# A change to a kernel

A Trainium2 kernel in Tile. Each change is traced through the code before it is run; then its result is given, and at the end why.

## The inputs

From the reference program:

~~~python
D_MODEL = 1024
BATCH = 1
SEQ = 512
DEPTH = 1
SB_HEADS = 8
SB_HEAD_DIM = 64
SB_WIDTH = SB_HEADS * SB_HEAD_DIM
Q_BLOCK = 128
CONV_GROUPS = 8
CONV_GROUP_DIM = 64
CONV_WIDTH = CONV_GROUPS * CONV_GROUP_DIM
CONV_KSIZE = 3
N_BRANCHES = 2
N_GROUPS = 4
EXPERTS_PER_GROUP = 8
N_EXPERTS = N_GROUPS * EXPERTS_PER_GROUP
TOP_K_IN_GROUP = 2
D_EXPERT = 256
NORM_EPS = 1e-6
IN_SIZES = (SB_WIDTH, SB_WIDTH, SB_WIDTH, CONV_WIDTH, CONV_WIDTH, CONV_WIDTH, D_MODEL, D_MODEL)
IN_PROJ_WIDTH = sum(IN_SIZES)
IN_SPLITS = tuple(int(s) for s in np.cumsum(IN_SIZES)[:-1])
GRID_W = 64
CTX_LEN = 256
EPS = 1e-6
N_HEADS = 8
N_KV_HEADS = 2
HEAD_DIM = 64
AXIS_ROPE_DIM = HEAD_DIM // 2
ROPE_THETA = 10000.0
HY_DIM = D_MODEL // 2
HY_ORDER = 2
HY_SHORT = 3
HY_EMB_BANDS = 16
HY_EMB_DIM = 1 + 2 * HY_EMB_BANDS
HY_FFN = 64
HY_FAST_DECAY = 0.3
HY_SLOW_DECAY = 1.5
HY_TARGET = 1e-2
Q_DIM = N_HEADS * HEAD_DIM
KV_DIM = N_KV_HEADS * HEAD_DIM
HY_COLS = (HY_ORDER + 1) * HY_DIM
def setup_inputs(seed=0):
    out = dict(first_inputs(seed))
    for name, value in second_inputs(seed + 1).items():
        if name != "x":
            out[name + "_2"] = value
    return out
def setup_inputs(seed=0):
    import zlib
    import numpy as np
    out = dict(_drawn_inputs(seed))
    spreads = {}
    factors = {'k_norm_g': 3.023,
     'b_router_group': 3.774,
     'b_router_expert': 2.779,
     'ctx_2': 3.385,
     'ada_b_2': 2.683,
     'norm_mix_g_2': 6.455,
     'norm_ffn_g_2': 28.336,
     'q_norm_g_2': 36.821,
     'k_norm_g_2': 38.227,
     'hy_conv_b_2': 6.514,
     'hf_b1_2': 7.449,
     'hf_b2_2': 6.213,
     'hf_b3_2': 4.853,
     'hf_freq_2': 8.0,
     'final_norm_g_2': 7.887}
    for name, (base, spread) in spreads.items():
        noise = np.random.default_rng([zlib.crc32(name.encode()), seed]).standard_normal(out[name].shape)
        drawn = base * np.exp(spread * noise) if base else spread * noise
        out[name] = __import__('jax').numpy.asarray(drawn.astype(out[name].dtype))
    for name, factor in factors.items():
        out[name] = (out[name] * factor).astype(out[name].dtype)
    return out
~~~

## The kernel

This version passes the check below. Parts that the changes do not touch are left out, as marked.

~~~python
import math
from contextlib import ExitStack
import numpy as np
import concourse.bass as bass
import concourse.tile as tile
from concourse import mybir
from concourse.masks import make_identity
F32 = mybir.dt.float32
F32R = mybir.dt.float32r
BF = mybir.dt.bfloat16
F16 = mybir.dt.float16
I32 = mybir.dt.int32
# ... lines 13 to 18 left out
D = 1024
# ... lines 20 to 34 left out
class Emit:
# ... lines 36 to 39 left out
    def dma(self, out, in_):
        return self.nc.sync.dma_start(out=out, in_=in_)
# ... lines 42 to 47 left out
    def split(self, hi, lo, src, eng=None):
        nc = self.nc
        nc.scalar.activation(hi, src, AF.Copy)
        (eng or nc.vector).tensor_tensor(lo, src, f32(hi), op=ALU.subtract)
    def wload(self, ap, pool=None, eng=None):
        w = (pool or self.wraw).tile([128, 1024], F32, name="wraw")
# ... lines 54 to 58 left out
        hi = self.whi.tile([128, 1024], F32R, name="whi")
        lo = self.wlo.tile([128, 1024], F32R, name="wlo")
        self.split(hi[:, :n], lo[:, :n], v, eng)
        return hi, lo
# ... lines 63 to 70 left out
        return self.ps2.tile([128, 512], F32, name="acc")
# ... lines 72 to 94 left out
    def x_tile(self):
        xp = self.xes.enter_context(self.tc.tile_pool(name="xp", bufs=1, side="right"))
        self.x = xp.tile([128, NT, D], F32, name="x_tok")
    def setup(self, es):
# ... lines 99 to 101 left out
        self.ps2 = es.enter_context(tc.tile_pool(name="ps2", bufs=2, space=PSUM))
        self.wraw = es.enter_context(tc.tile_pool(name="wraw", bufs=4))
        self.whi = es.enter_context(tc.tile_pool(name="whi", bufs=3))
        self.wlo = es.enter_context(tc.tile_pool(name="wlo", bufs=3))
# ... lines 106 to 158 left out
    def block1(self, es0):
# ... lines 160 to 163 left out
        with ExitStack() as es:
# ... lines 165 to 169 left out
            with ExitStack() as e2:
                at = e2.enter_context(tc.tile_pool(name="at", bufs=2))
# ... lines 172 to 182 left out
                def v_prep(c):
                    r = at.tile([128, 1280], F32, name="sg") if c < 2 else at.tile([128, 1284], F32, name="sn", bufs=SNB)
                    self.dma(r[:, :D], A["xT"][c])
                    raws.append(r)
                    for kk in range(2):
                        k = 2 * c + kk
                        h = r[:, kk * S:kk * S + S]
                        nc.scalar.activation(xh[:, k], h, AF.Copy, scale=gx[k])
                        nc.vector.scalar_tensor_tensor(xl[:, k], h, gx[k], f32(xh[:, k]), op0=ALU.mult, op1=ALU.subtract)
                    vw.append(self.wload(A["w1v"][c]))
# ... lines 193 to 226 left out
                em.close()
# ... lines 228 to 231 left out
                for t in range(NT):
                    p3 = pv[t].rearrange("p (h d) -> p h d", h=8)
                    nc.scalar.activation(vhl[:, t, :, 0:64], p3, AF.Copy, scale=rstd[:, t:t + 1])
                    nc.vector.scalar_tensor_tensor(vhl[:, t, :, 64:128], p3, rstd[:, t:t + 1], f32(vhl[:, t, :, 0:64]),
                                                   op0=ALU.mult, op1=ALU.subtract)
                nc.scalar.activation(vf, pv[0].rearrange("p (h d) -> p h d", h=8), AF.Copy, scale=rstd[:, 0:1])
# ... lines 238 to 244 left out
                def conv_tile(j):
# ... lines 246 to 255 left out
                    nc.scalar.activation(y, cu[:, :S], AF.Copy, scale=w[2])
# ... lines 257 to 273 left out
                def attn_head(p, par, qk):
# ... lines 275 to 292 left out
                    nc.scalar.activation(f[:, :1280], pz[:, :1280], AF.Sigmoid, scale=-1.0)
# ... lines 294 to 335 left out
                    of = at.tile([128, S], F32, name="of")
# ... lines 337 to 346 left out
            fill = Fill(self.ada(self.mes.enter_context(tc.tile_pool(name="ap", bufs=2, side="right"))))
            mg = self.mes.enter_context(tc.tile_pool(name="mg", bufs=1, side="right"))
            mh = mg.tile([128, KD, S], F32R, name="mh")
            ml = mg.tile([128, KD, S], F32R, name="ml")
            with ExitStack() as e2:
                self.banks(e2, 6)
                m2 = e2.enter_context(tc.tile_pool(name="mg2", bufs=2))
                for m in range(KD):
                    g = []
                    for i in range(2):
# ... lines 357 to 359 left out
                        g.append(s)
# ... lines 361 to 371 left out
    def out_proj(self, wd, mh, ml, tiles, gate=None, pool=None, fill=None):
# ... lines 373 to 393 left out
    def out_proj_tiles(self, wd, mh, ml, gate, pool, wpool):
# ... lines 395 to 411 left out
        for c in range(4):
            if c < 2:
                r = self.wraw.tile([128, 1024], F32, name="wraw")
# ... lines 415 to 419 left out
            ws.append(w)
# ... lines 421 to 428 left out
    def moe(self, fill):
# ... lines 430 to 436 left out
        with ExitStack() as es:
# ... lines 438 to 465 left out
            with ExitStack() as e2:
                r2 = e2.enter_context(tc.tile_pool(name="r2", bufs=2))
                mh, ml, ada = self.merged
                gb = r2.tile([128, D], F32, name="gb", bufs=1)
                self.dma(gb, A["g_ffn1"].to_broadcast([128, D]))
# ... lines 471 to 480 left out
                self.mes.close()
# ... lines 482 to 486 left out
                def row(t):
                    h2[t] = r2.tile([128, D], F32, name="h2", bufs=3)
                    stt(h2[t], self.x[:, t], rs[t // m][:, t % m:t % m + 1], gb, op0=ALU.mult, op1=ALU.mult)
                    self.store(h2d[t * 128:(t + 1) * 128, :], h2[t])
                def logits(t):
                    hT = []
                    for kk in range(2):
# ... lines 494 to 497 left out
                        hT.append(r2.tile([128, 512], F32, name="h2T", bufs=3))
# ... lines 499 to 621 left out
            def eload(ap):
                ne[0] += 1
                w = (we if ne[0] % 4 else self.wraw).tile([128, 1024], F32, name="wraw")
# ... lines 625 to 672 left out
            gw = T([NT], "gw")
            red(gw, ex, axis=AX.X, op=ALU.add)
            nc.vector.reciprocal(gw, gw)
# ... lines 676 to 681 left out
            tt(wt[:, 0], s2, gw, op=ALU.mult)
# ... lines 683 to 726 left out
            gs = [[eload(yt[t, c]) for c in range(2)] for t in range(NT)]
            ac, ve = nc.scalar.activation, nc.vector
            self.pes = ExitStack()
            self.xn = self.pes.enter_context(tc.tile_pool(name="xnp", bufs=1, side="right")).tile([128, NT, D], F32, name="xn4")
# ... lines 731 to 735 left out
            def add(t, c):
                stt(self.x[:, t], gs[t][c], wt[:, c, t:t + 1], self.x[:, t], op0=ALU.mult, op1=ALU.add)
# ... lines 738 to 761 left out
            ac(self.xn[:, 0], self.x[:, 0], AF.Copy, scale=ra[:, 0:1])
            ts(self.xn[:, 1], self.x[:, 1], ra[:, 1:2], None, op0=ALU.mult)
            next(B_), next(B_)
            ac(self.xn[:, 2], self.x[:, 2], AF.Copy, scale=ra[:, 2:3])
            rb = next(B_)
            ts(self.xn[:, 3], self.x[:, 3], rb, None, op0=ALU.mult)
    def ada(self, wpool):
# ... lines 769 to 775 left out
        for n in range(12):
# ... lines 777 to 781 left out
            for c in range(4):
                w = wpool.tile([128, 1024], F32, name="aw", bufs=3)
                self.dma(w, A["wada"][4 * n + c])
                for kk in range(2):
                    k = 2 * c + kk
                    for i in who:
# ... lines 788 to 793 left out
                        elif k == ADAP[0]:
                            nc.scalar.activation(acp[i], v, AF.Copy, scale=s_)
                        else:
                            t = wpool.tile([128, 512], F32, name="adt", bufs=1)
                            nc.scalar.activation(t, v, AF.Copy, scale=s_)
# ... lines 799 to 815 left out
    def modulated_T(self, xs, n, rstd, a, b, hh, hl, pool):
        nc = self.nc
        xn = pool.tile([128, n, D], F32, name="xn")
        for t in range(n):
            nc.scalar.activation(xn[:, t], xs(t), AF.Copy, scale=rstd[t])
        for k in range(KD):
# ... lines 822 to 825 left out
            if n == 4 and k % 2:
                nc.scalar.activation(f, p[:, :128 * n], AF.Identity, scale=a[:, k:k + 1], bias=b[:, k:k + 1])
# ... lines 828 to 831 left out
    def modulated_tile(self, t, rstd, a, b, hh, hl, pool, xn):
        nc = self.nc
        c = slice(t * 128, t * 128 + 128)
        nc.scalar.activation(xn, self.x[:, t], AF.Copy, scale=rstd)
        for kk in range(0, KD, 4):
            p = self.bank()
            f = pool.tile([128, 512], F32, name="hf", bufs=2)
            for k in range(4):
                o = slice(k * 128, k * 128 + 128)
                nc.tensor.transpose(p[:, o], xn[:, (kk + k) * 128:(kk + k) * 128 + 128], self.ident)
                if k % 2:
                    nc.scalar.activation(f[:, o], p[:, o], AF.Identity, scale=a[:, kk + k:kk + k + 1],
# ... lines 844 to 881 left out
    def dft_consts(self, pool, n):
        w = self.wraw.tile([128, 1024], F32, name="wraw")
# ... lines 884 to 905 left out
    def fold(self, sm, df, lo, up, i, eng=None):
        if i == 0:
            (eng or self.nc.vector).tensor_tensor(sm, lo, up, op=ALU.add)
            (eng or self.nc.vector).tensor_tensor(df, lo, up, op=ALU.subtract)
        else:
            stt = self.nc.vector.scalar_tensor_tensor
            stt(sm, lo, self.notlast[:, 0:1], up, op0=ALU.mult, op1=ALU.add)
            stt(df, up, self.notlast[:, 1:2], lo, op0=ALU.mult, op1=ALU.add)
# ... lines 914 to 927 left out
    def load_decay(self):
        n = self.ndecay = getattr(self, "ndecay", -1) + 1
        if n < 8:
            d = self.fpool.tile([128, 512], F32, name="fdec", bufs=2)
            self.dma(d, self.A["decay"][:, 2 * (n % 2) + n // 2 % 2])
            self.decays.append(d)
# ... lines 934 to 952 left out
    def filters(self, pool, psum):
# ... lines 954 to 962 left out
        for o in range(2):
# ... lines 964 to 967 left out
            for i in range(2):
                d = []
                for u in range(2):
# ... lines 971 to 1000 left out
                    d.append((sm, d1))
                    yield
                for j in range(2):
                    lo, up = d[0][j], d[1][j]
                    ab, ab2 = t512("fab"), t512("fab2")
                    self.fold(ab, ab2, lo, up, i)
# ... lines 1007 to 1037 left out
    def fillers(self):
# ... lines 1039 to 1043 left out
        self.filter_loads(fl.enter_context(tc.tile_pool(name="fl", bufs=1, side="right")))
        with ExitStack() as es:
            pool = es.enter_context(tc.tile_pool(name="fc", bufs=1, side="right"))
            yield from self.context(pool)
        with fl, ExitStack() as es:
            pool = es.enter_context(tc.tile_pool(name="ff", bufs=1, side="right"))
            psum = es.enter_context(tc.tile_pool(name="ffp", bufs=1, space=PSUM, side="right"))
            yield from self.filters(pool, psum)
    def block2(self, es0):
# ... lines 1053 to 1056 left out
        with ExitStack() as es:
# ... lines 1058 to 1069 left out
            with ExitStack() as e2:
# ... lines 1071 to 1073 left out
                def value(k):
# ... lines 1075 to 1079 left out
                    if k % 2:
                        nc.scalar.activation(f, p, AF.Identity, scale=sc, bias=bi)
                    else:
                        nc.scalar.activation(hh[:, k], p, AF.Identity, scale=sc, bias=bi)
# ... lines 1084 to 1093 left out
            self.man.close()
            self.pes.close()
            xd = tc.dram_tile([S, D], F32, name="xd2")
            self.store(xd.rearrange("(t p) d -> p t d", p=128), self.x)
            self.xes.close()
            with ExitStack() as e2:
                self.banks(e2, 6)
                ph = e2.enter_context(tc.tile_pool(name="hy", bufs=1))
                pw = e2.enter_context(tc.tile_pool(name="hyw", bufs=2))
# ... lines 1103 to 1108 left out
                for e in range(2):
                    w = self.wraw.tile([128, 1024], F32, name="wraw")
                    self.dma(w, A["dft"][e])
                    self.split(dh[:, e], dl[:, e], w, nc.gpsimd)
                for g in range(3):
                    ts_ = []
                    for j in range(4):
# ... lines 1116 to 1119 left out
                        nc.scalar.activation(o, p, AF.Identity, scale=w[1], bias=w[3])
                        stt(o[:, 0:S - 1], p[:, 1:S], w[0], o[:, 0:S - 1], op0=ALU.mult, op1=ALU.add)
                        stt(o[:, 1:S], p[:, 0:S - 1], w[2], o[:, 1:S], op0=ALU.mult, op1=ALU.add)
                        if g < 2:
                            f = pw.tile([128, S], F32, name="zf", bufs=4)
                            ts_.append(f)
# ... lines 1126 to 1145 left out
                for o in range(2):
# ... lines 1147 to 1172 left out
                    gs = [self.wload(A["idft"][c], eng=nc.gpsimd) for c in range(2)]
                    if o == 0:
                        for i in range(2):
                            P, Q = self.bank(), self.bank()
                            for p, (gh, gl), rows in ((P, gs[0], shared), (Q, gs[1], differ)):
                                for n, k in enumerate(rows):
# ... lines 1179 to 1189 left out
                            lo = pw.tile([128, S], F32, name="y2")
                            up = pw.tile([128, S], F32, name="y1")
                            if i == 0:
                                tt(lo, ps, Q, op=ALU.add)
                                tt(up, ps, Q, op=ALU.subtract)
                            else:
                                stt(lo, ps, self.notlast[:, 0:1], Q, op0=ALU.mult, op1=ALU.add)
                                stt(up, Q, self.notlast[:, 1:2], ps, op0=ALU.mult, op1=ALU.add)
                            tt(lo, lo, x1[:, 2 + i], op=ALU.mult)
                            tt(up, up, x1[:, i], op=ALU.mult)
                            sm = pw.tile([128, S], F32, name="y1")
                            df = pw.tile([128, S], F32, name="y2")
                            self.fold(sm, df, lo, up, i)
                            self.split(vhl[:, 0, i], vhl[:, 1, i], sm)
                            self.split(vhl[:, 0, 2 + i], vhl[:, 1, 2 + i], df)
                    else:
                        po = [self.bank() for _ in range(4)]
                        for c, rows in enumerate((shared, differ)):
                            gh, gl = gs[c]
                            for j in range(4):
                                p = po[j][:, c * 256:c * 256 + 256]
                                r = slice(j * 128, j * 128 + 128)
                                for n, k in enumerate(rows):
# ... lines 1213 to 1236 left out
            with ExitStack() as e2:
                at = e2.enter_context(tc.tile_pool(name="at2", bufs=2))
# ... lines 1239 to 1263 left out
                def q_prep(p_):
# ... lines 1265 to 1268 left out
                    for par in range(2):
# ... lines 1270 to 1272 left out
                        res.append(qs)
# ... lines 1274 to 1316 left out
                def values(h, pr, sm):
# ... lines 1318 to 1328 left out
                    if h % 2 == 0:
                        of.append(at.tile([128, S], F32, name="of2"))
# ... lines 1331 to 1341 left out
                for h in range(8):
                    cur = nxt
                    if h % 2 == 0 and h < 6:
                        nq.append(q_prep(h // 2 + 1))
# ... lines 1346 to 1353 left out
            mg = self.mes.enter_context(tc.tile_pool(name="mg2_", bufs=1, side="right"))
# ... lines 1355 to 1373 left out
                self.merged = mh, ml, g1, mg
    def top16(self, pool, src, n, vals, idx):
        nc = self.nc
        nc.vector.max(vals[:, 0:8], src)
        nc.vector.max_index(idx[:, 0:8], vals[:, 0:8], src)
        w = pool.tile([128, n], F32, name=f"mr{n}")
        nc.vector.match_replace(w, vals[:, 0:8], src, -3.0e38)
        nc.vector.max(vals[:, 8:16], w)
        nc.vector.max_index(idx[:, 8:16], vals[:, 8:16], w)
    def peer(self):
        tc, nc, A = self.tc, self.nc, self.A
        mm = nc.tensor.matmul
        tt, ts, stt = nc.vector.tensor_tensor, nc.vector.tensor_scalar, nc.vector.scalar_tensor_tensor
        red = nc.vector.tensor_reduce
        ND = NT - 1
        TD = 128 * ND
        gd = [tc.dram_tile([ND - 1, 128, 32, 128], F32, name=f"gd{j}") for j in range(4)]
        ad = tc.dram_tile([AHEAD, 128, TD], F32, name="ad")
        xd = tc.dram_tile([S, D], F32, name="xd")
        with ExitStack() as es:
            pp = es.enter_context(tc.tile_pool(name="pp", bufs=1))
            hh = pp.tile([128, KD, S], F32R, name="hph")
            hl = pp.tile([128, KD, S], F32R, name="hpl")
            ht = pp.tile([128, D], F32, name="htok")
            gg = pp.tile([128, 128], F32, name="gg")
            ei = pp.tile([128, 128], I32, name="ei")
            at = pp.tile([128, 128], F32, name="at")
            wt = pp.tile([128, 128], F32, name="wt")
            gy = pp.tile([128, D], F32, name="gy")
            g2 = pp.tile([128, D], F32, name="fg2")
            self.dma(g2, self.mod[0:1, 5 * D:6 * D].to_broadcast([128, D]))
            dn = es.enter_context(tc.tile_pool(name="dn", bufs=2))
            eb = es.enter_context(ExitStack())
            self.banks(eb, 6)
            a, b = self.pa, self.pb
            def u_chunk(c, eng=None):
                wh, wl = self.wload(A["puT"][c], eng=eng)
                p = self.acc()
                for k in range(KD):
                    s_ = slice(k * 128, k * 128 + 128)
                    self.mm3(p[:, :TD], wh[:, s_], wl[:, s_], hh[:, k, :TD], hl[:, k, :TD], k == 0, k == KD - 1)
                g = dn.tile([128, TD], F32, name="ga", bufs=4)
                nc.scalar.activation(g, p[:, :TD], AF.Gelu_apprx_tanh)
                if c < AHEAD:
                    self.dma(ad[c], g)
                    return None
                return g
            def ahead(n, eng=nc.gpsimd):
                for _ in range(n):
                    if nu[0] < AHEAD:
                        u_chunk(nu[0], eng)
                        nu[0] += 1
            nu = [0]
            with ExitStack() as e2s:
                pm = e2s.enter_context(tc.tile_pool(name="pm", bufs=1))
                mh, ml, g1, mg = self.merged
                r1 = pm.tile([128, D], F32, name="r1")
                r2 = pm.tile([128, D], F32, name="r2")
                self.dma(r1, self.mod[0:1, 4 * D:5 * D].to_broadcast([128, D]))
                self.dma(r2, A["g_ffn2"].to_broadcast([128, D]))
                stt(r1, r1, 1.0, r2, op0=ALU.add, op1=ALU.mult)
                self.dma(r2, self.mod[0:1, 3 * D:4 * D].to_broadcast([128, D]))
                proj = self.out_proj_tiles(A["w2o"], mh, ml, g1, mg, pm)
                next(proj)
                for t in range(NT):
                    next(proj, None)
                    xn = pm.tile([128, D], F32, name="xn", bufs=2)
                    ssq = self.small.tile([128, 1], F32, name="ssq1")
                    nc.scalar.activation(xn, self.x[:, t], AF.Square, accum_out=ssq)
                    rstd = self.row_rstd(ssq, 1, "rr1")
                    self.modulated_tile(t, rstd, a, b, hh, hl, pm, xn)
                    if t == ND - 1:
                        ahead(4, None)
                tt(ht, xn, r1, op=ALU.mult)
                tt(ht, ht, r2, op=ALU.add)
            self.store(xd.rearrange("(t p) d -> p t d", p=128), self.x)
            self.mes.close()
            self.xes.close()
            ga = es.enter_context(tc.tile_pool(name="gat", bufs=4, side="right"))
            er = es.enter_context(ExitStack())
# ... lines 1454 to 1460 stand in the diff
                    if i == 256:
                        return
                    ng[0] += 1
                    s = i % 128
                    if i == 128:
                        use(0)
# ... lines 1467 to 1473 stand in the diff
                    use(lag)
            def use(lag):
                while len(rows) > lag:
                    i, r = rows.pop(0)
                    s = i % 128
                    if i < GPOOL:
                        nc.gpsimd.tensor_tensor(r, r, ht, op=ALU.mult)
                        nc.scalar.activation(r, r, AF.Copy, accum_out=at[:, s:s + 1])
                    elif i < 128:
                        stt(r, r, 1.0, ht, op0=ALU.mult, op1=ALU.mult, accum_out=at[:, s:s + 1])
                    elif s == 0:
                        ts(gy, r, wt[:, 0:1], None, op0=ALU.mult)
                    else:
                        stt(gy, r, wt[:, s:s + 1], gy, op0=ALU.mult, op1=ALU.add)
            with ExitStack() as ek:
                pv = ek.enter_context(tc.tile_pool(name="pval", bufs=1))
                slot = pv.tile([128, 3, ND, 128], F32, name="slot")
                i16 = pv.tile([128, 2, 16], F16, name="i16")
                for half in range(2):
                    nc.gpsimd.iota(i16[:, half], pattern=[[1 + 3 * half, 16]], base=0, channel_multiplier=0,
                                   allow_small_or_imprecise_dtypes=True)
                pk = ek.enter_context(tc.tile_pool(name="pk", bufs=2))
                def scores(h):
                    val = pk.tile([128, NT, 2, 16], F32, name="tkv", bufs=3)
                    ixu = pk.tile([128, NT, 2, 16], U32, name="tki", bufs=3)
                    keys = pk.tile([128, 256], F32, name="keys")
                    self.dma(keys, A["pkeys"][h])
                    for half in range(2):
                        wh, wl = self.wload(A["pwq"][2 * h + half], eng=nc.gpsimd if h >= 0 else None)
                        ps = self.acc()
                        for k in range(KD):
                            c = slice(k * 128, k * 128 + 128)
                            self.mm3(ps, wh[:, c], wl[:, c], hh[:, k], hl[:, k], k == 0, k == KD - 1)
                        q = pk.tile([128, S], F32, name="pq")
                        nc.scalar.activation(q, ps, AF.Copy)
                        p3 = self.bank()
                        for t in range(NT):
                            c = slice(t * 128, t * 128 + 128)
                            mm(p3[:, c], lhsT=q[:, c], rhs=keys[:, half * 128:half * 128 + 128], start=True, stop=True)
                        sk = pk.tile([128, NT, 128], F32, name="sk")
                        nc.scalar.activation(sk, p3.rearrange("p (t n) -> p t n", t=NT), AF.Copy)
                        for t in range(NT):
                            self.top16(pk, sk[:, t], 128, val[:, t, half], ixu[:, t, half])
                        ahead(1)
                    return val, ixu
                def best16(h, val, ixu):
                    cand = pk.tile([128, NT, 80], F32, name="cand")
                    for o, i0, ni, nj in BLOCKS:
                        nc.gpsimd.tensor_tensor(
                            cand[:, :, o:o + ni * nj].rearrange("p t (i j) -> p t i j", i=ni),
                            val[:, :, 0, i0:i0 + ni, None].to_broadcast([128, NT, ni, nj]),
                            val[:, :, 1, None, 0:nj].to_broadcast([128, NT, ni, nj]), op=ALU.add)
                    best = pk.tile([128, NT, 16], F32, name="best")
                    pos = pk.tile([128, NT, 16], U32, name="pos")
                    for t in range(NT):
                        self.top16(pk, cand[:, t], 80, best[:, t], pos[:, t])
                    ahead(h % 2)
                    g = pk.tile([128, NT, 16], F32, name="gslot")
                    mx = pk.tile([128, NT], F32, name="bmx")
                    nm = pk.tile([128, NT], F32, name="bnm")
                    nc.scalar.activation(nm, best[:, :, 0], AF.Copy, scale=-1.0)
                    for t in range(NT):
                        nc.scalar.activation(g[:, t], best[:, t], AF.Exp, bias=nm[:, t:t + 1],
                                             accum_out=mx[:, t:t + 1])
                    nc.vector.reciprocal(mx, mx)
                    hs = slice(h * 16, h * 16 + 16)
                    tt(slot[:, 2, :, hs], g[:, :ND], mx[:, :ND, None].to_broadcast([128, ND, 16]), op=ALU.mult)
                    tt(gg[:, hs], g[:, ND], mx[:, ND:NT].to_broadcast([128, 16]), op=ALU.mult)
                    kf = pk.tile([128, NT, 2, 16], F16, name="kfl")
                    nc.scalar.activation(kf, ixu, AF.Copy)
                    u = [pk.tile([128, NT, 16], U32, name=f"pu{i}", bufs=1) for i in range(3)]
                    ts(u[0], pos, 2, 0x3c, op0=ALU.logical_shift_left, op1=ALU.bitwise_and)
                    ts(u[0], u[0], 0x40, None, op0=ALU.bitwise_or)
                    ts(u[1], pos, 4, 7, op0=ALU.logical_shift_right, op1=ALU.bitwise_xor)
                    tt(u[2], u[0], u[1], op=ALU.logical_shift_right)
                    tt(u[1], u[2], u[1], op=ALU.logical_shift_left)
                    tt(u[0], u[0], u[1], op=ALU.bitwise_xor)
                    ts(u[0], u[0], 0x3c, None, op0=ALU.bitwise_and)
                    e = pk.tile([128, 2, NT, 16], F32, name="e12")
                    for half in range(2):
                        pu = pk.tile([128, NT * 16, 2], F16, name=f"pu2{half}")
                        nc.scalar.activation(pu, (u[0] if half else u[2]).rearrange("p t k -> p (t k)")[:, :, None]
                                             .to_broadcast([128, NT * 16, 2]), AF.Copy)
                        eq = pk.tile([128, NT * 16, 16], F16, name="eq", bufs=2)
                        tt(eq.rearrange("p n (i j) -> p n i j", j=2), pu[:, :, None].to_broadcast([128, NT * 16, 8, 2]),
                           i16[:, half].rearrange("p (i j) -> p i j", j=2)[:, None].to_broadcast([128, NT * 16, 8, 2]),
                           op=ALU.is_equal)
                        eq4 = eq.rearrange("p (t k) i -> p t k i", t=NT)
                        tt(eq4, eq4, kf[:, :, half, None, :].to_broadcast([128, NT, 16, 16]), op=ALU.mult)
                        for n in (8, 4):
                            tt(eq[:, :, 0:n], eq[:, :, 0:n], eq[:, :, n:2 * n], op=ALU.add)
                        red(e[:, half].rearrange("p t k -> p (t k)"), eq[:, :, 0:4], axis=AX.X, op=ALU.add)
                    nc.scalar.activation(slot[:, 0:2, :, hs], e[:, :, :ND], AF.Copy)
                    ef = pk.tile([128, 16], F32, name="ef")
                    stt(ef, e[:, 0, ND], 128.0, e[:, 1, ND], op0=ALU.mult, op1=ALU.add)
                    nc.scalar.activation(ei[:, hs], ef, AF.Copy)
                cur = scores(0)
                for h in range(8):
                    nxt = scores(h + 1) if h < 7 else None
                    if h == 7:
                        ahead(TRANS)
                    best16(h, *cur)
                    if h:
                        gather(2)
                    cur = nxt
                for t in range(ND):
                    c = slice(t * 32, t * 32 + 32)
                    p = self.bank()
                    for j in range(3):
                        nc.tensor.transpose(p[:, j * 128:j * 128 + 128], slot[:, j, t], self.ident)
                    v = [p[:, j * 128:j * 128 + 128].rearrange("p (q n) -> p q n", n=4) for j in range(3)]
                    for i in range(2):
                        for j in range(2):
                            nc.scalar.activation(eT[:, c, j, :, i], v[j], AF.Copy)
                        nc.scalar.activation(eT[:, c, 2, :, i], v[2], AF.Copy, scale=WSCALE)
                    for i in range(2):
# ... lines 1590 to 1596 stand in the diff
                i1 = spare[:, 0:128]
                nc.gpsimd.iota(i1, pattern=[[1, 128]], base=0, channel_multiplier=0,
                               allow_small_or_imprecise_dtypes=True)
                ih = spare[:, 128:192].bitcast(F16).rearrange("p (a b) -> p a b", b=2)
                nc.vector.tensor_copy(spare[:, 128:192].bitcast(F16), i1)
                nu0, ng0 = nu[0], ng[0]
                for t in range(ND):
                    for q in range(32):
                        e = eT[:, t * 32 + q].rearrange("p j n i -> p (j n) i")
                        o = p2.tile([128, 8, 64, 2], F16, name="oh", bufs=3)
                        tt(o, ih[:, None].to_broadcast([128, 8, 64, 2]),
                           e[:, 0:8, None].to_broadcast([128, 8, 64, 2]), op=ALU.is_equal)
                        w = p2.tile([128, 8, 64, 2], F16, name="ohw", bufs=3)
                        for j in range(2):
                            tt(w[:, 4 * j:4 * j + 4], o[:, 4:8],
                               e[:, 8 + 4 * j:12 + 4 * j, None].to_broadcast([128, 4, 64, 2]), op=ALU.mult)
                        p = self.bank()
                        for i in range(4):
# ... lines 1615 to 1631 stand in the diff
            TG = TD - 128
            def v_prep(c, g, ah=None, al=None):
                if g is None:
                    g = dn.tile([128, TD], F32, name="ga", bufs=4)
# ... lines 1636 to 1650 stand in the diff
                return c, ah, al, wh, wl
            def v_mm(v, t):
                c, ah, al, wh, wl = v
                s_ = slice(t * 128, t * 128 + 128)
                for n in range(2):
                    o = slice(n * 512, n * 512 + 512)
                    self.mm3(yp[2 * t + n], ah[:, s_], al[:, s_], wh[:, o], wl[:, o], c == 0, c == 127)
            left = 256 - ng[0]
            n0 = int(left * GSHARE)
            em = es.enter_context(ExitStack())
# ... lines 1661 to 1666 stand in the diff
                    v_mm(v, t)
                g = ng_
                if c < AHEAD:
# ... lines 1670 to 1676 stand in the diff
            em.close()
            xl = {}
            for t in [ND] + list(range(ND)):
                xl[t] = self.wraw.tile([128, 1024], F32, name="wraw")
                self.dma(xl[t], xd[t * 128:t * 128 + 128, :])
            def last_norm(t):
                x, o = xl[t], ga.tile([128, D], F32, name="grow")
                ssq = self.small.tile([128, 2], F32, name="ssq2")
                for n in range(2):
                    c = slice(n * 512, n * 512 + 512)
                    tt(o[:, c], yp[2 * t + n] if t < ND else gy[:, c], g2[:, c], op=ALU.mult)
                    tt(x[:, c], x[:, c], o[:, c], op=ALU.add)
                    nc.scalar.activation(o[:, c], x[:, c], AF.Square, accum_out=ssq[:, n:n + 1])
                s_ = self.small.tile([128, 1], F32, name="ssq1")
                tt(s_, ssq[:, 0:1], ssq[:, 1:2], op=ALU.add)
                rstd = self.row_rstd(s_, 1, "rr1")
                for n in range(2):
                    c = slice(n * 512, n * 512 + 512)
                    stt(x[:, c], x[:, c], rstd, ht[:, c], op0=ALU.mult, op1=ALU.mult)
                    self.dma(self.out[t * 128:t * 128 + 128, c], x[:, c])
            last_norm(ND)
            for t in range(ND):
                for v in vl:
                    v_mm(v, t)
                last_norm(t)
    def everything(self):
        tc = self.tc
        with ExitStack() as es:
            self.setup(es)
            self.xes = es.enter_context(ExitStack())
            self.block1(es)
            fill = Fill(self.fillers())
            self.moe(fill)
            fill(None)
            self.block2(es)
            self.peer()
AHEAD = 80
ADAP = (3, 5, 7)
WE = 11
MFILL = 28
RSTEP = 256
SWB, SNB = 1, 2
TRANS = 4
GH = 66
BLOCKS = ((0, 0, 2, 16), (32, 2, 2, 8), (48, 4, 4, 4), (64, 8, 8, 2))
GLAST = 122
GPOOL = 16
GSHARE = 0.34
OVERFLOW = True
FPOOL = False
HE = (lambda n: n.vector, lambda n: n.gpsimd, lambda n: n.vector, lambda n: n.gpsimd)
WSCALE = 2.0 ** 14
EMPTY = 4096
MAGIC = 1.5 * 2.0 ** 23
TWO_PI = (6.28125, 1.9350051879882812e-3, 3.0199159819376e-07)
PI_LO = 3.1415925
V_G1 = 0
V_QG1 = 8
V_KG1 = 9
V_CW = 10
V_QG2 = 22
V_KG2 = 23
V_C = 32
V_CC = 40
V_GM2 = 48
V_GF2 = 56
V_HF = 64
V_HC = 68
NVEC = 116
def mtiles(w):
    k, m = w.shape
    return np.ascontiguousarray(w.reshape(k // 128, 128, m // 128, 128).transpose(2, 1, 0, 3)).reshape(m // 128, 128, k)
def ktiles(w):
    k, m = w.shape
    return np.ascontiguousarray(w.reshape(k // 256, 2, 128, m // 512, 512).transpose(3, 0, 2, 1, 4)).reshape(-1, 128, 1024)
def cols(v):
    return v.reshape(-1, 128).T
def tables():
    tr = np.arange(S)[::-1]
    inv = 10000.0 ** (-np.arange(0, 32, 2) / 32.0)
# ... lines 1757 to 1766 left out
    lo, hi = math.log(1e-2) / 0.3, math.log(1e-2) / 1.5
    dec = np.exp(-t01[:, None] * np.abs(np.linspace(hi, lo, 512)))
# ... lines 1769 to 1870 left out
~~~

## The check

Each version is built for the chip and then run in the instruction-level simulator with its race detector on. The run must end, and the outputs must be finite and agree with the reference within bounds. A version can fail by a data race, a semaphore race, a deadlock, NaN or inf, wrong values, a read of memory that it has not written, or a refusal by the build. The simulator fills memory that was never written with NaN and refuses most reads of bytes that still belong to an earlier tile. Tile gives a tile its slot at its first write; tiles of one tag take their slots in the order in which the code first writes them, while other ready work may be reordered; a deadlock over slots is found when the kernel is built.

## Change 1, to the kernel above

~~~diff
--- before.py
+++ after.py
@@ -1454,7 +1454,7 @@
             er_ = er.enter_context(tc.tile_pool(name="er", bufs=1, side="right"))
             eT = er_.tile([128, TD // 4, 4, 4, 2], F16, name="eT")
             es.enter_context(tc.manual_schedule(engines={mybir.EngineType.Pool}))
-            ng, rows = [0], []
+            ng, rows, more = [0], [], []
             def gather(n, lag=2):
                 for _ in range(n):
                     i = ng[0]
@@ -1467,7 +1467,8 @@
                         self.dma(ht, A["g_fin"].to_broadcast([128, D]))
                         nc.scalar.activation(wt, at, AF.Gelu_apprx_tanh)
                         nc.gpsimd.tensor_tensor(wt, wt, gg, op=ALU.mult)
-                    r = ga.tile([128, D], F32, name="grow")
+                    r = more[0].tile([128, D], F32, name="grow2", bufs=3) if more and (i - more[1]) % 7 < 3 else \
+                        ga.tile([128, D], F32, name="grow")
                     nc.gpsimd.indirect_dma_start(out=r, out_offset=None, in_=A["pu" if i < 128 else "pvr"],
                                                  in_offset=bass.IndirectOffsetOnAxis(ap=ei[:, s:s + 1], axis=0))
                     rows.append((i, r))
@@ -1590,7 +1591,9 @@
                         stt(eT[:, c, 3, :, i], v[2], WSCALE, eT[:, c, 2, :, i], op0=ALU.mult, op1=ALU.subtract)
             ev = es.enter_context(ExitStack())
             pg = ev.enter_context(tc.tile_pool(name="pg", bufs=1))
-            gs = pg.tile([128, 128, 128], F32, name="gs")
+            gb = pg.tile([128, 128 - AHEAD, 128], F32, name="gsb")
+            ga_ = er.enter_context(tc.tile_pool(name="pga", bufs=1, side="right")).tile([128, AHEAD, 128], F32, name="gsa")
+            gsp = (ga_, 0, AHEAD), (gb, AHEAD, 128)
             with ExitStack() as ek:
                 p2 = ek.enter_context(tc.tile_pool(name="pg2", bufs=2))
                 spare = self.wr.rearrange("p k e -> p (k e)")
@@ -1615,17 +1618,20 @@
                             for j in range(2):
                                 mm(p[:, i * 128:i * 128 + 128], lhsT=o[:, i].rearrange("p a b -> p (a b)"),
                                    rhs=w[:, 4 * j + i].rearrange("p a b -> p (a b)"), start=j == 0, stop=j == 1)
-                        nc.scalar.activation(gs[:, :, q * 4:q * 4 + 4], p.rearrange("p (t e) -> p e t", t=4), AF.Copy,
-                                             scale=1.0 / WSCALE)
+                        pe = p.rearrange("p (t e) -> p e t", t=4)
+                        for g_, lo, up in gsp:
+                            nc.scalar.activation(g_[:, :, q * 4:q * 4 + 4], pe[:, lo:up], AF.Copy, scale=1.0 / WSCALE)
                         n = 32 * t + q + 1
                         ahead(nu0 + (AHEAD - nu0) * n // (32 * ND) - nu[0], None)
                         gather(ng0 + GH * n // (32 * ND) - ng[0], 3)
                     if t < ND - 1:
                         for j in range(4):
-                            self.dma(gd[j][t], gs[:, j * 32:j * 32 + 32])
+                            for g_, lo, up in gsp:
+                                lo_, up_ = max(lo, j * 32), min(up, j * 32 + 32)
+                                if lo_ < up_:
+                                    self.dma(gd[j][t][:, lo_ - j * 32:up_ - j * 32], g_[:, lo_ - lo:up_ - lo])
                 ahead(AHEAD)
-            er.close()
-            vs = ev.enter_context(tc.tile_pool(name="vs", bufs=2))
+            vs = None
             eb.close()
             py = es.enter_context(tc.tile_pool(name="py", bufs=1, space=PSUM))
             yp = [py.tile([128, 512], F32, name=f"yp{i}") for i in range(2 * ND)]
@@ -1636,15 +1642,16 @@
                     self.dma(g, ad[c])
                 gw = dn.tile([128, TD], F32, name="gw", bufs=4)
                 self.dma(gw[:, :TG], gd[c // 32][:, :, c % 32].rearrange("t a n -> a t n"))
-                if c < 4 or c >= 126:
+                if c < AHEAD or c >= 126:
                     wh, wl = self.wload(A["pv"][c])
                 else:
-                    w = self.wraw.tile([128, 1024], F32, name="wraw")
+                    w = vs.tile([128, 1024], F32, name="vraw", bufs=3)
                     self.dma(w, A["pv"][c])
                     wh, wl = vs.tile([128, 1024], F32R, name="vhi"), vs.tile([128, 1024], F32R, name="vlo")
                     self.split(wh, wl, w)
                 nc.gpsimd.tensor_tensor(gw[:, :TG], gw[:, :TG], g[:, :TG], op=ALU.mult)
-                nc.gpsimd.tensor_tensor(gw[:, TG:], gs[:, c], g[:, TG:], op=ALU.mult)
+                gt = ga_[:, c] if c < AHEAD else gb[:, c - AHEAD]
+                nc.gpsimd.tensor_tensor(gw[:, TG:], gt, g[:, TG:], op=ALU.mult)
                 if ah is None:
                     ah, al = dn.tile([128, TD], F32R, name="wah"), dn.tile([128, TD], F32R, name="wal")
                 self.split(ah, al, gw)
@@ -1661,6 +1668,10 @@
             em.enter_context(tc.manual_schedule(engines={mybir.EngineType.DVE}))
             g = None
             for c in range(124):
+                if c == AHEAD:
+                    er.close()
+                    vs = ev.enter_context(tc.tile_pool(name="vs", bufs=2, side="right"))
+                    more += [vs, ng[0]]
                 ng_ = u_chunk(c + 1) if AHEAD <= c + 1 < 128 else None
                 v = v_prep(c, g)
                 for t in range(ND):
@@ -1670,7 +1681,7 @@
                     m = 256 - left + n0 * (c + 1) // AHEAD
                 else:
                     m = 256 - left + n0 + (left - n0) * min(c + 1 - AHEAD, GLAST - AHEAD) // (GLAST - AHEAD)
-                gather(m - ng[0], 3)
+                gather(m - ng[0], 6 if more else 3)
             use(0)
             gl = [g] + [u_chunk(c) for c in (125, 126, 127)]
             vl = [v_prep(124 + i, gl[i], *((hh[:, i, :TD], hl[:, i, :TD]) if i > 1 else ())) for i in range(4)]
~~~

### Trace

1. The hunks in order.
 - `more` is a new empty list beside `ng, rows`.
 - In `gather`, the row tile is either `grow2` (3 slots, pool `more[0]`) or `grow` (4 slots, pool `ga`).
 - `gs` [128,128,128] F32 splits into `gb` [128,48,128] in `pg` (left) and `ga_` [128,80,128] in `pga` (right, on `er`). `gsp` lists both with bounds (0,80) and (80,128).
 - The PSUM evacuation becomes two activations per bank, and the spills to `gd` are cut at 80.
 - `er.close()` and the old `vs` pool leave this place; `vs = None`.
 - `v_prep` uses `wload` for c < 80 or c >= 126, otherwise `vs` tiles with a new tag `vraw` (3 slots). The last token tile is read from `ga_` or `gb`.
 - At c == 80 `er` closes, `vs` opens on the right, and `more` is filled.
 - The loop's gather lag becomes 6 once `more` is set.

2. Evacuation shapes. `pe = p.rearrange("p (t e) -> p e t", t=4)` is [128,128,4]. `pe[:, 0:80]` goes to `ga_[:, :, q*4:q*4+4]`, which is [128,80,4]; `pe[:, 80:128]` goes to `gb[:, :, ...]`, which is [128,48,4]. Both are ScalarE reads of PSUM with an SBUF F32 output, which the PSUM page of the Trainium skill allows. With q = 0, 15, 31 the columns are 0:4, 60:64, 124:128, so all 128 columns of both tiles are written on each t. The matmuls fill all four 128-column parts of `p` beforehand. Nothing is left unwritten.

3. The spills. ND = 3, so t = 0 and 1 are spilled. j = 0 gives `lo_,up_` = 0,32 from `ga_`; for `gb`, max(80,0)=80 against 32 is skipped. j = 1 gives 32,64 from `ga_`. j = 2 gives 64,80 from `ga_` into columns 0:16, and 80,96 from `gb[:, 0:16]` into columns 16:32. j = 3 takes 96,128 from `gb[:, 16:48]` into 0:32. Every `gd[j][t]` column is written exactly once. The later read `gd[c // 32][:, :, c % 32]` finds c = 79 at j = 2, column 15, and c = 80 at column 16. Both match. Overwriting at the next t is a tracked write after read on the same tiles.

4. The in-place part for the last token tile: `gt = ga_[:, c] if c < AHEAD else gb[:, c - AHEAD]`. c = 0 reads `ga_[:,0]`, c = 79 reads `ga_[:,79]`, c = 80 reads `gb[:,0]`, c = 127 reads `gb[:,47]`. All are [128,128], in range, and hold t = 2, since no later write happens. The GpSimd operands are all SBUF. Correct.

5. Is `ga_` freed while still needed? `er.close()` runs at the top of c = 80, after `v_prep(79)` emitted the last `ga_` read. `v_prep(80)` and later use `gb`. The last `eT` reads are in the one-hot loops. So `vs` tiles laid over this space must wait for releases whose accessors are all earlier in the code, and Tile tracks them. Closed by the `c < AHEAD` test.

6. Do the pool stacks nest? The right side holds `gat`, then `er`'s pool, then `pga`. `er.close()` pops `pga`, then `er`; `vs` then sits above `gat`. At the end `es` unwinds `py` and `ev` (`vs` right, `pg` left) before `gat`, because `ga` was entered earlier. On the left nothing opens above `pg` after `ek` closes; `py` is PSUM. The order is last in, first out.

7. Space. `gb` is 48*128*4 = 24576 bytes and `ga_` is 40960; together 65536, as `gs` was. `eT` is 96*32*2 = 6144. In the one-hot phase the sum is unchanged. For c < 80 the old code had `gs` plus 16384 for `vs`; the new one has `gs` plus 6144. From c = 80, `vs` holds vhi 8192 + vlo 8192 + vraw 12288 + grow2 12288 = 40960, inside the 47104 released. No phase grows.

8. Names. `v_prep` closes over `vs`, which is None until c = 80, but its `else` branch runs only for 80 <= c < 126, by which time it is assigned. `more += [vs, ng[0]]` runs in `peer` itself and extends the list that `gather` closes over. `ga_` does not rebind `ga`, the gather pool. `gb`, `pe`, `lo`, `up`, `g_` clash with no later use in `peer`. The only remaining read of the old `gs` was in `v_prep`, and it is replaced.

9. `wload` for c = 4..79: does sharing three `whi`/`wlo` slots block? For c < 79 only `v_prep(c)` draws one per trip and `v_mm` consumes it in the same trip. At c = 79 the order is `u_chunk(80)`, then `v_prep(79)`; the first is consumed by its own matmuls. From c = 80 only `u_chunk` draws. At the end `u_chunk(125..127)` are consumed before `v_prep(126)` and `v_prep(127)` take two of three slots; 124 and 125 hold the two vhi/vlo slots. Each slot wait is on a tile whose readers stand earlier in the code. `vraw` frees after its split, so it cannot accumulate.

10. Gather counts. Seven `gather(2)` calls give 14; GH adds 66, so ng = 80 when the v loop starts; left = 176, n0 = int(59.84) = 59. At c = 79, m = 80 + 59*80//80 = 139. So `more[1]` = 139, already past 128, and `use(0)` at i = 128 precedes it. At c = 121, m = 139 + 117 = 256; later calls ask for none.

11. Do seven slots carry lag 6? Rows 139,140,141 take `grow2`; 142..145 take `grow`; 146 restarts `grow2`. At entry the pending rows are 136,137,138 in `grow`. Rows 139..141 fill `grow2` and bring pending to six. Row 142 takes the fourth `grow` slot (row 135 was used); then `use(6)` emits 136. Row 143 takes 136's slot, 144 takes 137's, 145 takes 138's. Row 146 needs 139's `grow2` slot, and 139 was used after row 145 was appended. Middle, i = 200: (200-139)%7 = 5, `grow`; its predecessor in the four-slot rotation is row 193, used after row 199. Last, i = 255: 116%7 = 4, same rotation. So each allocation follows the emitted use of its slot's old row. The final `use(0)` drains the last six.

12. Could manually ordered Pool and DVE lock each other? A Pool gather of i waits on DVE's `stt` of i-7, emitted earlier; that `stt` waits on the gather of i-7, earlier still on Pool. DVE splits wait on Pool multiplies of the same trip, which precede the trip's gathers. The first `grow2` gather waits for `ga_`'s release by the Pool multiply of c = 79, earlier on that queue. A `vraw` load on SP waits for that same release, whose accessors all stand earlier in the code. All edges point backward in code order, so no cycle forms.

13. Values. `use` still pops rows in order, so `gy` sums in the same sequence; i >= 128 rows use `wt`, written at i = 128. The `wload` split and the `vs` split both produce the copy and the residual. Nothing changes numerically.

14. Weighing. No fault was found. The riskiest new access is the overlay of `vs` tiles, including gather targets, on `ga_`; it is closed by `c < AHEAD` selecting `ga_` only before `er.close()`, and the seven-slot rotation is closed by lag 6. What stays unseen is allocator behaviour for a pool opened mid-loop. The forecast is a pass.

Verdict before the run: it passes the check (chance of passing: 87 in 100).

### Result

The version passed the check. It also gave the right result on a Trainium2 chip.

## Why change 1 passed

A near version deadlocked:

~~~text
DeadlockException: Deadlock detected!
Tile gw_19467 (needed by I-19468, InstDMACopy from kernel.py::41) is waiting for a slot of tag 'gw' (without tag= or offset=, a tile's tag is its name) of pool 'dn' (bufs=4); all of that tag's slots are held by gw_19152, gw_19232, gw_19312, gw_19387.
Tile grow_19114 (needed by I-19117, InstDMACopy from kernel.py::1472) is waiting for a slot of tag 'grow' (without tag= or offset=, a tile's tag is its name) of pool 'gat' (bufs=4); all of that tag's slots are held by grow_18957, grow_19036, grow_19105, grow_19109.
[cut]
~~~

From that version to this one:

~~~diff
--- before.py
+++ after.py
@@ -1468,5 +1468,5 @@
                         nc.scalar.activation(wt, at, AF.Gelu_apprx_tanh)
                         nc.gpsimd.tensor_tensor(wt, wt, gg, op=ALU.mult)
-                    r = more[0].tile([128, D], F32, name="grow2", bufs=3) if more and i % 7 > 3 else \
+                    r = more[0].tile([128, D], F32, name="grow2", bufs=3) if more and (i - more[1]) % 7 < 3 else \
                         ga.tile([128, D], F32, name="grow")
                     nc.gpsimd.indirect_dma_start(out=r, out_offset=None, in_=A["pu" if i < 128 else "pvr"],
@@ -1672,5 +1672,5 @@
                     er.close()
                     vs = ev.enter_context(tc.tile_pool(name="vs", bufs=2, side="right"))
-                    more.append(vs)
+                    more += [vs, ng[0]]
                 ng_ = u_chunk(c + 1) if AHEAD <= c + 1 < 128 else None
                 v = v_prep(c, g)
~~~

The easiest place to break was the row rotation under `gather(m - ng[0], 6 if more else 3)`: with lag 6, a slot's old row must be used before the slot is taken again. At the switch `ng[0]` is 139, and 136, 137 and 138 are still unused in `grow`. `(i - more[1]) % 7 < 3` sends 139, 140 and 141 to `grow2`, so 142 takes 135's slot, 143 takes 136's (used after 142), and 146 takes 139's (used after 145).

The near version's `i % 7 > 3` gives only 139 to `grow2` before row 144. Rows 140 to 143 go to `grow`, and 143 needs 138's slot. Row 138 is used only after 144, in trip c = 82. That `stt` follows trip 82's splits on the manually ordered DVE. One of them, the split of `gw`, needs trip 82's Pool multiply into `gw`, which stands behind gather 143 on the manually ordered Pool: a cycle.

The message names `grow_19114` as waiting. The spacing of the ids identifies it, by inference, as row 143, with 138, 140, 141 and 142 holding the slots. The four held `gw` tiles are likely loads from trip 82 on. The rule comes from the code's two manual orders and the message's slot accounting.

The trace in hindsight. The forecast was right. Step 11 decided it: "Rows 139,140,141 take `grow2`; 142..145 take `grow`", with each old row used before its slot returns. Step 12 adds that Pool's wait on DVE points backward, which is the edge the near version turns forward. Step 10's counts recompute: 14 + 66 = 80, left 176, n0 59, m = 139 at c = 79, 256 at c = 121. Step 7's bytes recompute too: 40960 used within 47104 released. The build settles step 14's doubt about a pool opened inside the loop, and the chip run gave right results with `vs` laid over the freed space.

To carry over. When a change splits a rotating buffer over two tags and raises the consumption lag, trace the first rows after the switch: each reused slot's old row must have its consumer emitted before the new write, or at least that consumer must not depend, directly or through a manually ordered queue, on work that stands behind that write.
